# A change to a kernel

A Trainium2 kernel in Tile. Each change is traced through the code before it is run; then its result is given, and at the end why.

## The inputs

From the reference program:

~~~python
D_MODEL = 1024
BATCH = 1
SEQ = 1024
DEPTH = 1
DEC_BATCH = 8
DEC_SEQ = 1
PAST_LEN = 8192
PAGE_SIZE = 128
D_CONV = D_MODEL
CONV_A_WIDTH = 31
D_SSM = D_MODEL
SSM_HEAD_DIM = 64
SSM_HEADS = D_SSM // SSM_HEAD_DIM
SSM_GROUPS = 2
D_STATE = 128
SSM_CONV_WIDTH = 4
SSM_CHUNK = 128
D_XBC = D_SSM + 2 * SSM_GROUPS * D_STATE
D_MIX = D_CONV + D_SSM
D_IN = 2 * D_CONV + D_SSM + D_XBC + SSM_HEADS
D_FF = 2816
FFN_RES_WEIGHT = 0.5
NORM_EPS = 1e-5
kernel_name = "hybrid_conformerconv_ssd_macaron_step"
_first_inputs = setup_inputs
_narrow_inputs = setup_inputs
~~~

The reference program's inputs, by name, type and shape:

~~~text
x_prompt: float32 [1, 1024, 1024]
x_sample: float32 [8, 1, 1024]
state_conv_a: float32 [1, 8, 30, 1024]
state_conv_b: float32 [1, 8, 3, 1536]
state_ssm: float32 [1, 8, 16, 64, 128]
ffn1_norm: float32 [1, 1024]
ffn1_w_gate: float32 [1, 1024, 2816]
ffn1_w_up: float32 [1, 1024, 2816]
ffn1_w_down: float32 [1, 2816, 1024]
mix_norm: float32 [1, 1024]
w_in: float32 [1, 1024, 4624]
conv_dw_w: float32 [1, 31, 1024]
conv_dw_b: float32 [1, 1024]
conv_ln_g: float32 [1, 1024]
conv_ln_b: float32 [1, 1024]
ssm_conv_w: float32 [1, 4, 1536]
ssm_conv_b: float32 [1, 1536]
ssm_dt_bias: float32 [1, 16]
ssm_a_log: float32 [1, 16]
ssm_d: float32 [1, 16]
ssm_norm: float32 [1, 1024]
w_out: float32 [1, 2048, 1024]
ffn2_norm: float32 [1, 1024]
ffn2_w_gate: float32 [1, 1024, 2816]
ffn2_w_up: float32 [1, 1024, 2816]
ffn2_w_down: float32 [1, 2816, 1024]
final_norm: float32 [1024]
~~~

## The kernel

This version passes the check below. Parts that the changes do not touch are left out, as marked.

~~~python
import numpy as np
import concourse.bass as bass
import concourse.tile as tile
from concourse import mybir
F32 = mybir.dt.float32
F32R = mybir.dt.float32r
I32 = mybir.dt.int32
AF = mybir.ActivationFunctionType
ALU = mybir.AluOpType
P = 128
D_ = 1024
KT = 8
FF = 2816
NFT = FF // P
# ... lines 15 to 17 left out
WA = 31
WB = 4
EPS = 1e-5
NPR = 512
# ... lines 22 to 28 stand in the diff
_o = 0
for _n, _w in (
    ("ffn1_norm", 8), ("mix_norm", 8), ("ffn2_norm", 8), ("final_norm", 8),
    ("dw_w", 8 * WA), ("dw_b", 8), ("ln_g", 8), ("ln_b", 8),
    ("sc_w", 12 * WB), ("sc_b", 12), ("ssm_norm", 8), ("dskip", 8),
    ("dt_bias", 16), ("a_log", 16),
):
    _V[_n] = (_o, _w)
    _o += _w
# ... lines 38 to 43 stand in the diff
    n = 1
    for d in x.shape[1:]:
        n *= d
    return n
# ... lines 48 to 53 stand in the diff
        t, e = self.ready[name]
        return t + (eng.own if e is eng else LATENCY)
# ... lines 56 to 69 stand in the diff
    def note(self, eng, reads, write, cost):
        self.settle(reads, write)
        s = max(eng.t, self.used.get(write, 0.0), self.at(write, eng))
        for r in reads:
            s = max(s, self.at(r, eng))
        e = s + cost
        eng.t = eng.free(s, e)
        self.ready[write] = (e, eng)
        for r in reads:
            self.used[r] = max(self.used.get(r, 0.0), e)
    def can(self, eng, names, now, tol, but=None):
        if eng.t > now + eng.ahead:
            return False
        lim = max(eng.t, now) + tol if eng.ahead else now - MARGIN
        for q in self.late:
            if q is but:
                break
            if q[2] in names:
                return False
        return all(self.at(n, eng) <= lim for n in names)
    def pump(self, now):
        again = True
        while again:
            again = False
# ... lines 94 to 100 stand in the diff
    def __init__(self, clk, eng, cost, own, ahead):
        self.clk, self.eng, self.cost, self.own, self.ahead, self.t = clk, eng, cost, own, ahead, 0.0
    def free(self, s, e):
        return e
    def __getattr__(self, op):
        f = getattr(self.eng, op)
        def call(*a, **k):
            aps = [x for x in (*a, *k.values()) if hasattr(x, "shape")]
            out = k["out"] if "out" in k else a[0]
            self.clk.note(self, [named(x) for x in aps if x is not out], named(out), self.cost(op, aps, k))
            return f(*a, **k)
        return call
class Queue(Eng):
    line = 0.0
    def free(self, s, e):
        return s + 0.5
def cost_v(op, aps, k):
    return 0.07 + (0.0062 if op == "reciprocal" else 0.00104) * max(size(x) for x in aps) + 0.06 * any(hasattr(k.get(q), "shape") for q in ("scalar", "scalar1"))
class CostS:
    def __init__(self):
        self.table = None
    def __call__(self, op, aps, k):
        c = 0.095 + 0.00083 * size(k["out"]) + 0.0935 * sum(hasattr(k.get(q), "shape") for q in ("scale", "bias"))
# ... lines 124 to 138 left out
def body(tc, xt0, xt1, vec, tri, eye, hexp, wgu1, wgu2,
# ... lines 140 to 142 left out
    PS = bass.MemoryType.PSUM
    cons = tc.alloc_tile_pool(name="cons", bufs=1)
    wp = tc.alloc_tile_pool(name="wp", bufs=3)
# ... lines 146 to 148 left out
    pm = tc.alloc_tile_pool(name="pm", bufs=4, space=PS)
    px = tc.alloc_tile_pool(name="px", bufs=4, space=PS)
    dr = tc.alloc_tile_pool(name="dr", bufs=1, space=bass.MemoryType.DRAM)
    clk = Clock()
    V = Eng(clk, nc.vector, cost_v, 0.12, AHEAD_V)
    S = Eng(clk, nc.scalar, CostS(), 0.05, AHEAD_S)
    T = Eng(clk, nc.tensor, cost_t, 0.0, 0.0)
    D = Queue(clk, nc.sync, cost_d, 0.0, 0.0)
    A = Queue(clk, nc.scalar, cost_d, 0.0, 0.0)
    G = nc.gpsimd
    uid = [0]
    def store(out, in_):
        clk.defer(D, [in_], out, lambda: D.dma_start(out=out, in_=in_))
    def need(eng, *tiles, banks=0):
        return eng, [named(t) for t in tiles], banks
    def slot(n=SLOT, dt=F32, nm="s"):
        uid[0] += 1
        t = sp.tile([P, SLOT], dt, tag="slot", name=f"{nm}{uid[0]}")
        return t[:, :n]
    def tiny(n, nm="t", dt=F32, bufs=None):
        uid[0] += 1
        return tp.tile([P, n], dt, tag=f"tiny{nm}", name=f"{nm}{uid[0]}", bufs=bufs)
    banks = [[0.0, None] for _ in range(4)]
    def aux():
        uid[0] += 1
        t = px.tile([P, 512], F32, tag="aux", name=f"aux{uid[0]}")
        min((q for q in banks if q[1] is None), key=lambda q: q[0])[1] = t
        return t
    def drop(t):
        q = next(q for q in banks if q[1] is t)
        q[0], q[1] = clk.used.get(named(t), 0.0), None
# ... lines 180 to 197 stand in the diff
    def fmm(out, lhsT, rhs):
        T.matmul(out, lhsT, rhs, start=True, stop=True)
    def tr(out, in_, idn):
        T.transpose(out, in_, idn)
    vc = cons.tile([P, NV], F32, name="vc")
    D.dma_start(out=vc[:, :32], in_=vec[:, :32])
    def vv(nm, i=0, w=1):
        o = _V[nm][0] + i
        return vc[:, o:o + w]
# ... lines 207 to 215 left out
    def constants():
        D.dma_start(out=triu, in_=tri)
        D.dma_start(out=wdt_raw, in_=wdt)
        D.dma_start(out=sext[:, :WB - 1], in_=scb)
        yield need(S, wdt_raw)
        w3 = wdt_raw.rearrange("p (k m) -> p k m", k=KT)
        S.activation(out=wdt_hl[:, :, 0], in_=w3, func=AF.Copy)
        yield need(V, wdt_hl)
        V.tensor_tensor(out=wdt_hl[:, :, 1], in0=w3, in1=wdt_hl[:, :, 0].bitcast(F32), op=ALU.subtract)
        yield need(S, vc)
        S.activation(out=aneg, in_=vv("a_log", 0, 16), func=AF.Exp)
        yield need(V, aneg)
        V.tensor_scalar(out=aneg, in0=aneg, scalar1=-1.0, scalar2=None, op0=ALU.mult)
    uctx = cons.tile([P, KT, WA - 1], F32, name="uctx")
    xctx = cons.tile([P, 12, WB - 1], F32, name="xctx")
    hst = [cons.tile([P, 512], F32, name=f"hst{g}") for g in range(2)]
    xsp = [dr.tile([KT, P, NTOK[h]], F32, name=f"xsp{h}") for h in range(2)]
# ... lines 233 to 257 stand in the diff
        for k in range(nk):
            ah, al = acts[k]
            wh = hi[:, k * m:k * m + m]
            wl = lo[:, k * m:k * m + m]
            for j, (ww, aa) in enumerate(((wh, ah), (wh, al), (wl, ah))):
                for q, (c, n) in zip(ps, blocks or BLOCKS[h]):
                    T.matmul(q[:m, :n], ww, aa[:, c:c + n], start=k == 0 and j == 0, stop=k == nk - 1 and j == 2)
            if k % CHUNK == CHUNK - 1:
                run.step()
    def rsqrt_small(v, n):
# ... lines 268 to 270 left out
        V.tensor_scalar(out=t, in0=v.bitcast(I32), scalar1=1, scalar2=None, op0=ALU.logical_shift_right)
        V.tensor_scalar(out=y.bitcast(I32), in0=t, scalar1=-1, scalar2=0x5F3759DF, op0=ALU.mult, op1=ALU.add)
        for _ in range(3):
            V.scalar_tensor_tensor(out=a, in0=y, scalar=-0.5, in1=y, op0=ALU.mult, op1=ALU.mult)
            V.tensor_tensor(out=a, in0=a, in1=v, op=ALU.mult)
            V.scalar_tensor_tensor(out=y, in0=a, scalar=1.5, in1=y, op0=ALU.add, op1=ALU.mult)
        return y
    def rstd_stat(acc, n, dim):
        nch = -(-n // P)
        ps = aux()
# ... lines 281 to 284 left out
        V.tensor_scalar(out=v, in0=ps[:, :nch], scalar1=1.0 / dim, scalar2=EPS, op0=ALU.mult, op1=ALU.add)
        drop(ps)
        return rsqrt_small(v, nch)
    def spread(y, n):
        pb = [aux()]
# ... lines 290 to 295 left out
    def gather(pb, n, out, scale=1.0):
# ... lines 297 to 300 left out
    def rstd_task(acc, n, dim, out):
        yield need(T, acc, banks=1)
        y = rstd_stat(acc, n, dim)
        yield need(T, y, banks=1 + (n > NPR))
        pb = spread(y, n)
        yield need(S, *pb)
        gather(pb, n, out)
    def add_sq(acc, t, first):
# ... lines 309 to 312 left out
        S.activation(out=q, in_=t, func=AF.Square)
        clk.defer(V, [q], acc, lambda: V.tensor_tensor(out=acc, in0=acc, in1=q, op=ALU.add))
    def rms_task(st, h, gname, spill=None):
        n = NTOK[h]
        rs = slot(n, nm="rs")
        yield from rstd_task(st.acc, n, D_, rs)
        hn = []
        last = None
        for k in range(KT + 1):
            if k < KT:
                yield need(V, st.x[k], rs)
                t = slot(n, nm="hn")
                V.scalar_tensor_tensor(out=t, in0=st.x[k][:, :n], scalar=vv(gname, k), in1=rs, op0=ALU.mult, op1=ALU.mult)
                if spill:
                    store(spill[k], st.x[k][:, :n])
                st.x[k] = None
            if last is not None:
                yield need(S, last)
# ... lines 331 to 336 stand in the diff
        while len(st.x) < min(d + 2, KT):
            t = slot(NTOK[h], nm="x")
            D.dma_start(out=t, in_=src[len(st.x)])
# ... lines 340 to 350 stand in the diff
        def gate(f):
# ... lines 352 to 358 stand in the diff
            if late_norm:
                for q, o, r in each(ps, h, t, st.rs):
                    V.tensor_tensor(out=o, in0=q, in1=r, op=ALU.mult)
                S.activation(out=t, in_=t, func=AF.Silu)
            else:
                for q, o in each(ps, h, t):
                    S.activation(out=o, in_=q, func=AF.Silu)
            return ps
        def up(f):
            def go(w):
                cur["u"] = mmt(h)
                mm3(cur["u"], w, st.hn, h, KT)
            def post():
                t = cur.pop(("t", f))
                for q, o in each(cur.pop("u"), h, t):
                    V.tensor_tensor(out=o, in0=o, in1=q, op=ALU.mult)
                if late_norm:
                    V.tensor_tensor(out=t, in0=t, in1=st.rs, op=ALU.mult)
                hs[f] = split(t, h)
# ... lines 378 to 394 stand in the diff
                    add_sq(st.acc, st.x[d], d == 0)
# ... lines 396 to 402 stand in the diff
            c, m = ((0, TAIL), (TAIL, n - TAIL))[b]
            def go(w):
                if b == 0:
                    kept[d] = w
                cur["d"] = [mmt(1)[0]]
                mm3(cur["d"], kept[d], [hs[f0 + i] for i in range(nf)], h, nf, blocks=((c, m),))
            def post():
                o = st.x[d][:, c:c + m]
                V.scalar_tensor_tensor(out=o, in0=cur["d"][0][:, :m], scalar=0.5, in1=o, op0=ALU.mult, op1=ALU.add)
                if d == 0:
                    st.acc = slot(m, nm="acc")
# ... lines 414 to 422 stand in the diff
                out += [gate(done), up(done)]
                done += 1
            if last and gi == len(groups) - 1:
                out += [end(d, b) for b in range(2) for d in range(KT)]
            else:
                out += [down(gi, d) for d in range(KT)]
        return out
    def win_units(h, st, mx):
        def ready():
            return st.hn is not None
        n = NTOK[h]
        cur = {}
        def mmul(m, post):
# ... lines 436 to 442 stand in the diff
                for q, o in each(cur.pop(KT + i), h, sg):
                    S.activation(out=o, in_=q, func=AF.Sigmoid)
            def post_a():
                sg = cur["sg"]
# ... lines 447 to 449 left out
                else:
                    S.activation(out=u[:, :WA - 1], in_=uctx[:, i, :], func=AF.Copy)
                for q, o, r in each(cur.pop(i), h, u[:, WA - 1:], sg):
                    V.tensor_tensor(out=o, in0=r, in1=q, op=ALU.mult)
                if h == 0:
                    S.activation(out=uctx[:, i, :], in_=u[:, NPR:NPR + WA - 1], func=AF.Copy)
                else:
                    store(ca_p[i], u[:, NPR:NPR + WA - 1])
                mx.u.append(u)
            return [mmul(KT + i, post_b), mmul(i, post_a)]
        def dtu():
            def go(w):
                ps = cur["dt"] = mmt(h)
                for k, (ah, al) in enumerate(st.hn):
                    both = wdt_hl[:, k].rearrange("p j m -> p (j m)")
                    for j, (ww, aa) in enumerate(((both, ah), (both[:, :HEADS], al))):
                        for q, (c, w) in zip(ps, BLOCKS[h]):
                            T.matmul(q[:ww.shape[-1], :w], ww, aa[:, c:c + w], start=k == 0 and j == 0,
                                     stop=k == KT - 1 and j == 1)
                    run.step()
            def post():
# ... lines 471 to 477 stand in the diff
                r = slot(SLOT, nm="xr")
                if h == 0:
                    G.memset(r[:, :WB - 1], 0.0)
                else:
                    S.activation(out=r[:, :WB - 1], in_=xctx[:, i, :], func=AF.Copy)
                for q, o in each(ps, h, r[:, WB - 1:]):
                    S.activation(out=o, in_=q, func=AF.Copy)
                if h == 0:
                    S.activation(out=xctx[:, i, :], in_=r[:, NPR:NPR + WB - 1], func=AF.Copy)
                    S.activation(out=sext[:, WB - 1, i, :], in_=r[:, NPR + WB - 1:NPR + WB - 1 + NS], func=AF.Copy)
                else:
                    store(cb_p[i], r[:, NPR:NPR + WB - 1])
                run.add([taps(i, r)], True)
            return mmul(24 + i, post)
        def taps(i, r):
            yield need(S, r)
            y = slot(n, nm="xc")
            S.activation(out=y[:, :NPR], in_=r[:, :NPR], func=AF.Identity, scale=vv("sc_w", i * WB), bias=vv("sc_b", i))
            if h == 0:
                pr = tiny(NS * WB, "cs").rearrange("p (k b) -> p k b", b=NS)
                yield need(V, sext)
                V.tensor_tensor(out=pr, in0=sext[:, :, i], op=ALU.mult,
                                in1=vv("sc_w", i * WB, WB)[:, :, None].to_broadcast([P, WB, NS]))
# ... lines 501 to 504 left out
            for k in range(1, WB):
                yield need(V, y)
                V.scalar_tensor_tensor(out=y[:, :NPR], in0=r[:, k:k + NPR], scalar=vv("sc_w", i * WB + k),
                                       in1=y[:, :NPR], op0=ALU.mult, op1=ALU.add)
            del r
            yield need(S, y)
            S.activation(out=y, in_=y, func=AF.Silu)
# ... lines 512 to 515 left out
        def zu(i):
            def post():
                z = slot(n, nm="z")
                for q, o in each(cur.pop(16 + i), h, z):
                    S.activation(out=o, in_=q, func=AF.Silu)
                store(zsp[h][i], z)
                mx.z += 1
                if i == KT - 1:
                    st.hn = None
            return mmul(16 + i, post)
        out = []
        for i in range(KT):
            out += glu(i)
        out.append(dtu())
# ... lines 530 to 538 stand in the diff
                if j == 0:
                    reload(st, h, xsp[h], d)
                cur["p"] = mmt(h)
                mm3(cur["p"], w, mx.ysh if j else mx.yah, h, KT)
            def post():
                for q, o in each(cur["p"], h, st.x[d]):
                    V.tensor_tensor(out=o, in0=q, in1=o, op=ALU.add)
                if j:
# ... lines 547 to 562 stand in the diff
        nch = NCH + (h == 0)
        w = nch * HEADS
        yield need(T, mx.dtT, banks=1)
        ps = aux()
# ... lines 567 to 576 left out
        V.tensor_tensor(out=c3(x), in0=p4[:, :, 0], op=ALU.add,
                        in1=vv("dt_bias", 0, 16)[:, None, :].to_broadcast([P, nch, HEADS]))
        yield need(V, x)
        V.tensor_tensor(out=c3(x), in0=c3(x), in1=p4[:, :, 1], op=ALU.add)
        drop(ps)
        yield need(V, x)
        e = tl("de")
        V.scalar_tensor_tensor(out=e, in0=x, scalar=-1.0, in1=x, op0=ALU.mult, op1=ALU.max)
        yield need(S, e)
        S.activation(out=e, in_=e, func=AF.Exp, scale=-1.0)
        yield need(V, e)
        q = tl("dq")
        V.tensor_scalar(out=q, in0=e, scalar1=2.0, scalar2=None, op0=ALU.add)
# ... lines 590 to 592 left out
        V.tensor_tensor(out=e, in0=e, in1=q, op=ALU.mult)
        yield need(V, e)
        V.tensor_tensor(out=q, in0=e, in1=e, op=ALU.mult)
        yield need(V, q)
        p = tl("dp")
        V.tensor_scalar(out=p, in0=q, scalar1=1.0 / 17, scalar2=None, op0=ALU.mult)
# ... lines 599 to 601 left out
        V.tensor_scalar(out=x, in0=x, scalar1=0.0, scalar2=None, op0=ALU.max)
        V.scalar_tensor_tensor(out=p, in0=p, scalar=1.0, in1=e, op0=ALU.add, op1=ALU.mult)
        yield need(V, p)
        mx.dt = tl("dt")
        V.scalar_tensor_tensor(out=mx.dt, in0=p, scalar=2.0, in1=x, op0=ALU.mult, op1=ALU.add)
        yield need(V, mx.dt)
        mx.a = tl("da")
        V.tensor_tensor(out=c3(mx.a), in0=c3(mx.dt), op=ALU.mult,
                        in1=aneg[:, None, :].to_broadcast([P, nch, HEADS]))
        mx.dtT = None
        W = NCH * HEADS
        yield need(T, mx.a, banks=1)
# ... lines 614 to 618 left out
        S.activation(out=acsT[:W], in_=ps[:W, :P], func=AF.Copy)
        store(acsd[h].rearrange("c h t -> (c h) t"), acsT[:W])
        mx.cd = tiny(W, "cd", bufs=1)
        S.activation(out=mx.cd, in_=ps[:, P:P + W], func=AF.Copy)
        drop(ps)
        yield need(T, acsT, banks=1)
# ... lines 625 to 627 left out
        mx.acs = tiny(W, "acs", bufs=1)
        S.activation(out=mx.acs, in_=ps[:, :W], func=AF.Copy)
        drop(ps)
        yield need(V, mx.acs)
        mx.dte = tiny(W, "dte", bufs=1)
        V.tensor_tensor(out=mx.dte, in0=mx.cd, in1=mx.acs, op=ALU.subtract)
        yield need(S, mx.dte)
        S.activation(out=mx.dte, in_=mx.dte, func=AF.Exp)
        S.activation(out=mx.cd, in_=mx.cd, func=AF.Exp)
    def ssd_steps(h, mx):
        def loads(k):
# ... lines 639 to 645 left out
            if h or c:
                ee = rp.tile([P, 4, P], F32, tag="ee", name=f"ee{h}{k}")
                for j in range(2):
                    src = acsd[h][c, g * 8:g * 8 + 8].rearrange("(t j) i -> j t i", j=2)[j]
                    D.dma_start(out=ee[j * HD:(j + 1) * HD], in_=src[None].to_broadcast([HD, 4, P]))
            return ab, ee
        def chunk(k, ab, ee):
# ... lines 653 to 709 left out
            src = yp
# ... lines 711 to 721 left out
            else:
                yield need(V, yo, ee)
                src = slot(512, nm="t1")
# ... lines 725 to 746 left out
    def sample_steps(mx):
        n = NTOK[0]
        o = NCH * HEADS
        yield need(T, mx.dt, mx.a, banks=1)
        ps = aux()
        for j, src in enumerate((mx.dt, mx.a)):
# ... lines 753 to 764 left out
        pb = aux()
# ... lines 766 to 769 left out
        S.activation(out=bc[:NS], in_=pb[:NS], func=AF.Copy)
# ... lines 771 to 780 left out
        S.activation(out=da.rearrange("p (t b) -> p t b", t=KT), in_=ps3[:, :, 1], func=AF.Exp)
# ... lines 782 to 789 left out
        todo = [(g, bh, t) for g in range(2) for bh in range(2) for t in range(g * 4, g * 4 + 4)]
# ... lines 791 to 833 left out
        mx.ya = []
# ... lines 835 to 887 left out
        mx.sum = acc
    def ln_steps(h, mx):
# ... lines 890 to 892 left out
        mx.sum = None
        yield need(T, acc, banks=1 + (h == 0))
        mu = slot(n, nm="mu")
        pb = [aux()]
# ... lines 897 to 912 left out
        rs = slot(n, nm="rs")
# ... lines 914 to 921 left out
    def gate_steps(h, mx):
# ... lines 923 to 941 left out
        for g in range(2):
            rs = slot(n, nm="rs")
# ... lines 944 to 948 left out
    def mix_tasks(h, mx, other):
# ... lines 950 to 960 left out
        def gate():
            yield lambda: mx.ssd_done and (h == 1 or mx.sample_done)
            del mx.xs[KT:]
            yield from gate_steps(h, mx)
            mx.gate_done = True
            yield lambda: other.ffns > h and mx.ya_ready
            mx.ysh = []
            for i in range(KT):
                yield need(S, mx.xs[i])
                mx.ysh.append(split(mx.xs[i], h))
                mx.xs[i] = None
            mx.ys_ready = True
# ... lines 973 to 983 left out
    def final_task(st, acc, yt, c, n, direct=False):
        yield need(T, acc, banks=1)
        y = rstd_stat(acc, n, D_)
        yield need(T, y, banks=1 + (n > NPR))
        pb = spread(y, n)
        rs = pb[0][:, :min(n, NPR)]
        if not direct:
            rs = slot(n, nm="rs")
# ... lines 992 to 1001 left out
    class Runner:
        def __init__(self):
            self.tasks = []
            self.first = []
        def add(self, gens, urgent=False):
            (self.first if urgent else self.tasks).extend([None, g] for g in gens)
        def one(self, tol):
            for tasks in (self.first, self.tasks):
                for tk in tasks:
                    q = tk[0]
                    if callable(q) and not q():
                        continue
                    if isinstance(q, tuple) and not (clk.can(q[0], q[1], T.t, tol) and spare(q[2], T.t)):
                        continue
# ... lines 1016 to 1021 left out
        def step(self):
            clk.pump(T.t)
            while self.one(0.0) or self.one(TOL):
                clk.pump(T.t)
        def until(self, ready):
            tries = 0
            while not ready():
                self.step()
# ... lines 1030 to 1070 stand in the diff
        m.dt_done = m.ssd_done = m.sample_done = m.gate_done = m.ya_ready = m.ys_ready = False
    run = Runner()
    def act(fn):
        return ("act", fn)
# ... lines 1075 to 1086 stand in the diff
        sb.x = []
        for k in range(KT):
            t = slot(NTOK[1], nm="x")
            D.dma_start(out=t, in_=xt1[k])
            sb.x.append(t)
    def first_norm_b():
        load_b()
        def go():
            sb.acc = slot(NTOK[1], nm="acc")
            for k in range(KT):
                yield need(S, sb.x[k])
                add_sq(sb.acc, sb.x[k], k == 0)
            yield from rms_task(sb, 1, "ffn1_norm")
        run.add([go()])
    prog = f1a[:6] + [act(first_norm_b)] + f1a[6:] + [start_norm(sa, 0, "mix_norm")] + f1b[:LEAD]
    prog += [act(lambda: run.add(mix_tasks(0, mx[0], sb)))] + win_units(0, sa, mx[0])
# ... lines 1103 to 1112 stand in the diff
        sa.rs = slot(n, nm="rs")
        sa.late = True
        raw = wp.tile([P, 1024], F32, tag="raw", name="wr0", bufs=RAWS)
# ... lines 1116 to 1130 stand in the diff
            sa.hn.append(split_scaled(sa.x[k], 0, vv("ffn1_norm", k)))
            if k < 2:
                c = slice(k * 512, (k + 1) * 512)
                S.activation(out=hi[:, c], in_=raw[:, c], func=AF.Copy)
                V.tensor_tensor(out=lo[:, c], in0=raw[:, c], in1=hi[:, c].bitcast(F32), op=ALU.subtract)
            if k > 1:
                clk.settle([named(sa.acc)], None)
                add_sq(sa.acc, sa.x[k - 2], k == 2)
        ws = {0: (hi, lo), 1: parts(1, raws.pop(1))}
        for k in (KT - 2, KT - 1):
            add_sq(sa.acc, sa.x[k], False)
        clk.settle([named(ws[1][1])], None)
        clk.settle([named(sa.acc)], None)
        def first_norm():
            yield from rstd_task(sa.acc, n, D_, sa.rs)
# ... lines 1146 to 1184 stand in the diff
SAMPLE_LATE = True
CHUNK = 1
AHEAD_V = 1.3
AHEAD_S = 1.3
# ... lines 1189 to 1191 left out
def prep(inputs):
# ... lines 1193 to 1196 left out
    def tT(a):
        return np.ascontiguousarray(a.T.reshape(-1, P, a.shape[0]))
# ... lines 1199 to 1201 left out
    def cols(v):
        return v.reshape(-1, P).T
    parts = [cols(g[n]) for n in ("ffn1_norm", "mix_norm", "ffn2_norm", "final_norm")]
    parts.append(g["conv_dw_w"].T.reshape(KT, P, WA).transpose(1, 0, 2).reshape(P, -1))
    parts += [cols(g[n]) for n in ("conv_dw_b", "conv_ln_g", "conv_ln_b")]
    parts.append(g["ssm_conv_w"].T.reshape(12, P, WB).transpose(1, 0, 2).reshape(P, -1))
    parts += [cols(g["ssm_conv_b"]), cols(g["ssm_norm"]), cols(np.repeat(g["ssm_d"], HD))]
# ... lines 1209 to 1216 left out
    for i in (1, 2):
        gt = ktile(g[f"ffn{i}_w_gate"])
        up = ktile(g[f"ffn{i}_w_up"])
        d[f"wgu{i}"] = np.ascontiguousarray(np.stack([gt, up], 2))
        d[f"wd{i}"] = ktile(g[f"ffn{i}_w_down"])
    d["win"] = ktile(g["w_in"][:, :36 * P])
    wdt = g["w_in"][:, 36 * P:]
    d["wdt"] = np.ascontiguousarray(wdt.reshape(KT, P, HEADS).transpose(1, 0, 2).reshape(P, -1))
    d["wout"] = ktile(g["w_out"]).reshape(KT, P, 2, 1024)
# ... lines 1226 to 1229 left out
OUTS = {
    "yt0": (KT, P, NTOK[0]), "yt1": (KT, P, NTOK[1]),
# ... lines 1232 to 1234 left out
def post(r):
    y0 = r["yt0"].reshape(D_, -1).T
    y1 = r["yt1"].reshape(D_, -1).T
    c = np.ascontiguousarray
    return (
        c(np.concatenate([y0[:NPR], y1], 0)[None]),
        c(y0[NPR:][:, None, :]),
        c(r["ca_p"].reshape(D_, WA - 1).T[None, None]),
        c(r["cb_p"].reshape(-1, WB - 1).T[None, None]),
        c(r["st_p"].T.reshape(HEADS, HD, P)[None, None]),
        c(r["ca_s"].reshape(D_, WA - 1, NS).transpose(2, 1, 0)[None]),
        c(r["cb_s"].transpose(3, 1, 2, 0).reshape(NS, WB - 1, -1)[None]),
        c(r["st_s"].transpose(2, 1, 0, 3).reshape(NS, HEADS, HD, P)[None]),
    )
# ... lines 1249 to 1255 stand in the diff
        args[k] = nc.dram_tensor(k, a.shape, mybir.dt.from_np(a.dtype), kind="ExternalInput").ap()
    for k, s in OUTS.items():
        args[k] = nc.dram_tensor(k, s, F32, kind="ExternalOutput").ap()
    with tile.TileContext(nc) as tc:
        body(tc, **args)
    r = _run(nc, [arrays], core_ids=[0])
    return post({k: np.array(r.results[0][k]) for k in OUTS})
~~~

## The check

Each version is built for the chip and then run in the instruction-level simulator with its race detector on. The run must end, and the outputs must be finite and agree with the reference within bounds. A version can fail by a data race, a semaphore race, a deadlock, NaN or inf, wrong values, a read of memory that it has not written, or a refusal by the build. The simulator fills memory that was never written with NaN and refuses most reads of bytes that still belong to an earlier tile. Tile gives a tile its slot at its first write; tiles of one tag take their slots in the order in which the code first writes them, while other ready work may be reordered; a deadlock over slots is found when the kernel is built.

## Change 1, to the kernel above

~~~diff
--- before.py
+++ after.py
@@ -22,7 +22,7 @@
 NTOK = (NPR + NS, NPR)
 BLOCKS = (((0, 260), (260, 260)), ((0, 512),))
 GROUPS = (6, 5, 5, 6)
-GROUPS_LAST = (6, 6, 6, 4)
+GROUPS7 = (3, 4, 4, 4, 3, 4)
 SLOT = 552
 NCH = 4
 _V = {}
@@ -38,6 +38,11 @@
 NV = _o
 class State:
     pass
+class Unit:
+    def __init__(self, src, cols, go, post, ready, own=False, fill=None, free=None):
+        self.src, self.cols, self.go, self.post, self.ready = src, cols, go, post, ready
+        self.own, self.fill, self.free = own, fill, free
+        self.rings = 1 if fill else 2 * (src is not None and not own)
 def named(x):
     return (getattr(x, "tensor", None) or x).name
 def size(x):
@@ -48,6 +53,7 @@
 class Clock:
     def __init__(self):
         self.ready, self.used, self.late = {}, {}, []
+        self.count, self.turn = 0, None
     def at(self, name, eng):
         if name not in self.ready:
             return 0.0
@@ -56,14 +62,18 @@
     def reuse(self, new, old):
         self.used[named(new)] = max(self.used.get(named(old), 0.0), self.ready.get(named(old), (0.0,))[0])
     def defer(self, eng, reads, write, fn):
-        self.late.append((eng, [named(r) for r in reads], named(write), fn))
+        self.late.append((eng, [named(r) for r in reads], named(write), fn, self.count))
+        self.count += 1
+    def emit(self, q):
+        was, self.turn = self.turn, q[4]
+        q[3]()
+        self.turn = was
     def settle(self, reads, write):
         i = 0
         while i < len(self.late):
-            eng, r, w, fn = self.late[i]
-            if w in reads or w == write or write in r:
-                self.late.pop(i)
-                fn()
+            _, r, w, _, at = self.late[i]
+            if (w in reads or w == write or write in r) and (self.turn is None or at < self.turn):
+                self.emit(self.late.pop(i))
                 i = 0
             else:
                 i += 1
@@ -94,7 +104,7 @@
             for q in self.late:
                 if self.can(q[0], q[1] + [q[2]], now, 0.0, q):
                     self.late.remove(q)
-                    q[3]()
+                    self.emit(q)
                     again = True
                     break
 class Eng:
@@ -180,18 +190,15 @@
     def spare(n, now):
         return sum(q[1] is None and q[0] <= now for q in banks) >= n
     mms = []
+    def bank():
+        uid[0] += 1
+        t = pm.tile([P, 512], F32, tag="mm", name=f"mm{uid[0]}")
+        if len(mms) >= 4:
+            clk.reuse(t, mms.pop(0))
+        mms.append(t)
+        return t
     def mmt(h, side=False):
-        uid[0] += 1
-        if side:
-            return [aux() for _ in BLOCKS[h]]
-        out = []
-        for b in range(len(BLOCKS[h])):
-            t = pm.tile([P, 512], F32, tag="mm", name=f"mm{uid[0]}_{b}")
-            if len(mms) >= 4:
-                clk.reuse(t, mms.pop(0))
-            mms.append(t)
-            out.append(t)
-        return out
+        return [aux() if side else bank() for _ in BLOCKS[h]]
     def each(ps, h, *tiles):
         for q, (c, n) in zip(ps, BLOCKS[h]):
             yield (q[:, :n], *(t[:, c:c + n] for t in tiles))
@@ -233,25 +240,19 @@
     zsp = [dr.tile([KT, P, NTOK[h]], F32, name=f"zsp{h}") for h in range(2)]
     acsd = [dr.tile([NCH, HEADS, P], F32, name=f"acsd{h}") for h in range(2)]
     bcd = dr.tile([4, NS, P], F32, name="bcd")
-    def split(t, h):
-        n = NTOK[h]
+    def split(t, h, n=None):
+        n = n or NTOK[h]
         hi = slot(n, F32R, "hi")
         lo = slot(n, F32R, "lo")
         S.activation(out=hi, in_=t[:, :n], func=AF.Copy)
         clk.defer(V, [t, hi], lo, lambda: V.tensor_tensor(out=lo, in0=t[:, :n], in1=hi.bitcast(F32), op=ALU.subtract))
         return hi, lo
-    def split_scaled(t, h, scale, late=False):
+    def split_scaled(t, h, scale):
         n = NTOK[h]
         hi = slot(n, F32R, "hi")
         lo = slot(n, F32R, "lo")
         S.activation(out=hi, in_=t[:, :n], func=AF.Copy, scale=scale)
-        def rest():
-            V.scalar_tensor_tensor(out=lo, in0=t[:, :n], scalar=scale, in1=hi.bitcast(F32), op0=ALU.mult,
-                                   op1=ALU.subtract)
-        if late:
-            clk.defer(V, [t, hi], lo, rest)
-        else:
-            rest()
+        V.scalar_tensor_tensor(out=lo, in0=t[:, :n], scalar=scale, in1=hi.bitcast(F32), op0=ALU.mult, op1=ALU.subtract)
         return hi, lo
     def mm3(ps, w, acts, h, nk, m=P, blocks=None):
         hi, lo = w
@@ -331,6 +332,35 @@
                 hn.append(split(last, h))
             last = t
         st.hn = hn
+    def norm7(st, h, gname, rs, whole):
+        n = NTOK[h]
+        m = n // 2
+        st.hn7, tt = [None] * KT, []
+        for k in range(KT // 2):
+            ts = []
+            for j in (k, k + KT // 2):
+                yield need(V, st.x[j], rs)
+                t = slot(n, nm="hn")
+                V.scalar_tensor_tensor(out=t, in0=st.x[j][:, :n], scalar=vv(gname, j), in1=rs, op0=ALU.mult, op1=ALU.mult)
+                yield need(S, t)
+                st.hn7[j] = split(t, h, n if whole or j > k else m)
+                ts.append(t)
+            up, dn = ts
+            a, b = slot(n, nm="t12"), slot(n, nm="t34")
+            yield need(V, up, dn)
+            V.tensor_tensor(out=a[:, :m], in0=up[:, m:], in1=up[:, :m], op=ALU.subtract)
+            V.tensor_tensor(out=b[:, :m], in0=dn[:, m:], in1=up[:, m:], op=ALU.subtract)
+            yield need(V, a)
+            V.tensor_tensor(out=a[:, m:], in0=dn[:, m:], in1=a[:, :m], op=ALU.subtract)
+            yield need(V, a)
+            V.tensor_tensor(out=b[:, m:], in0=dn[:, :m], in1=a[:, m:], op=ALU.subtract)
+            both = []
+            for t in (a, b):
+                yield need(S, t)
+                both.append(split(t, h))
+            tt.append(both)
+            del ts, up, dn, a, b, t
+        st.tt = tt
     def reload(st, h, src, d):
         if d == 0:
             st.x = []
@@ -340,11 +370,11 @@
             st.x.append(t)
     def always():
         return True
-    def ffn_units(h, st, wgu, wd, late_norm=False, rows=None, last=None):
-        groups = GROUPS_LAST if last else GROUPS
+    def ffn_units(h, st, wgu, wd, late_norm=False, rows=None, last=None, plain=None):
+        groups = GROUPS if plain is None else GROUPS7
         starts = [sum(groups[:g]) for g in range(len(groups))]
         def ready():
-            return st.hn is not None and st.normed
+            return st.hn is not None
         n = NTOK[h]
         hs = {}
         cur = {}
@@ -352,7 +382,7 @@
             def go(w, side=False):
                 cur["g", f] = mmt(h, side)
                 mm3(cur["g", f], w, st.hn, h, KT)
-            return (wgu[f][:, 0, :], 1024, go, lambda: post_gate(f), ready)
+            return Unit(wgu[f][:, 0, :], 1024, go, lambda: post_gate(f), ready)
         def post_gate(f):
             t = cur["t", f] = slot(n, nm="sg")
             ps = cur.pop(("g", f))
@@ -378,17 +408,21 @@
                 if f == NFT - 1:
                     st.hn = None
                     st.ffns += 1
-            return (wgu[f][:, 1, :], 1024, go, post, ready)
+            return Unit(wgu[f][:, 1, :], 1024, go, post, ready)
         def down(gi, d):
             f0, nf = starts[gi], groups[gi]
             def go(w):
                 if rows is not None and gi == 0:
                     reload(st, h, rows, d)
-                cur["d"] = mmt(h)
+                side = cur["side"] = plain is not None and h == 0 and spare(2, T.t)
+                cur["d"] = mmt(h, side)
                 mm3(cur["d"], w, [hs[f0 + i] for i in range(nf)], h, nf)
             def post():
                 for q, o in each(cur["d"], h, st.x[d]):
                     V.scalar_tensor_tensor(out=o, in0=q, scalar=0.5, in1=o, op0=ALU.mult, op1=ALU.add)
+                if cur["side"]:
+                    for q in cur["d"]:
+                        drop(q)
                 if gi == len(groups) - 1:
                     if d == 0:
                         st.acc = slot(n, nm="acc")
@@ -396,7 +430,7 @@
                 if d == KT - 1:
                     for i in range(nf):
                         hs.pop(f0 + i)
-            return (wd[d][:, f0 * P:(f0 + nf) * P], nf * P, go, post, always)
+            return Unit(wd[d][:, f0 * P:(f0 + nf) * P], nf * P, go, post, always)
         kept = {}
         def end(d, b):
             f0, nf = starts[-1], groups[-1]
@@ -414,9 +448,115 @@
                 add_sq(st.acc, o, d == 0)
                 if d == KT - 1 and b == 0:
                     last(c, m)
-            return (None if b else wd[d][:, f0 * P:(f0 + nf) * P], nf * P, go, post, always, True)
+            return Unit(None if b else wd[d][:, f0 * P:(f0 + nf) * P], nf * P, go, post, always, own=True)
+        def seven(f):
+            m = n // 2
+            c = {}
+            def prod(j, pb, new):
+                def acts():
+                    if j in (1, 2, 3):
+                        o = m if j == 3 else 0
+                        return [[t[:, o:o + m] for t in st.hn7[k + 4 * (j > 1)]] for k in range(4)]
+                    o = m if j in (4, 6) else 0
+                    return [[t[:, o:o + m] for t in both[j in (4, 7)]] for both in st.tt]
+                def go(w):
+                    if new:
+                        c[pb] = bank()
+                    hi, lo = w
+                    for k, (ah, al) in enumerate(acts()):
+                        wh, wl = hi[:, k * P:(k + 1) * P], lo[:, k * P:(k + 1) * P]
+                        for i, (ww, aa) in enumerate(((wh, ah), (wh, al), (wl, ah))):
+                            T.matmul(c[pb][:, :m], ww, aa, start=new and k + i == 0, stop=k == 3 and i == 2,
+                                     skip_group_check=True)
+                        run.step()
+                return go
+            def add(a, b, op=ALU.subtract):
+                t = slot(512, nm="ws")
+                clk.defer(V, [a, b], t, lambda: V.tensor_tensor(out=t, in0=a, in1=b, op=op))
+                return t
+            def fill(j):
+                def go(raw):
+                    if j == 1:
+                        c["g"] = raw
+                    if j == 5:
+                        g, u = c["g"], raw
+                        c["u"] = u
+                        c[5] = add(u[:, :512], u[:, 512:], ALU.add)
+                        c[6] = add(c[5], g[:, :512])
+                        c[3] = add(g[:, 512:], c[6])
+                        c[7] = add(g[:, :512], u[:, :512])
+                        mine[4].free = [c[7]]
+                    if j in (1, 2):
+                        return c["g"][:, (j - 1) * 512:j * 512]
+                    return c.pop("u")[:, 512:] if j == 4 else c.pop(j)
+                return go
+            def copy(pb, nm, o):
+                if nm not in c:
+                    c[nm] = slot(2 * m, nm=nm)
+                S.activation(out=c[nm][:, o:o + m], in_=c[pb][:, :m], func=AF.Copy)
+            def post(j):
+                if j == 1:
+                    copy("x", "pa", 0)
+                elif j == 5:
+                    copy("y", "pa", m)
+                elif j == 2:
+                    c["t"] = slot(n, nm="sg")
+                    V.tensor_tensor(out=c["t"][:, :m], in0=c.pop("z")[:, :m], in1=c["pa"][:, :m], op=ALU.add)
+                elif j == 6:
+                    copy("x", "pb", 0)
+                elif j == 3:
+                    t = c["t"]
+                    V.tensor_tensor(out=t[:, m:], in0=c.pop("y")[:, :m], in1=c["pb"][:, :m], op=ALU.add)
+                    S.activation(out=t, in_=t, func=AF.Silu)
+                elif j == 7:
+                    V.tensor_tensor(out=c["pb"][:, m:], in0=c["x"][:, :m], in1=c.pop("pa")[:, m:], op=ALU.add)
+                else:
+                    t = c.pop("t")
+                    V.tensor_tensor(out=t[:, :m], in0=t[:, :m], in1=c.pop("x")[:, :m], op=ALU.mult)
+                    V.tensor_tensor(out=t[:, m:], in0=t[:, m:], in1=c.pop("pb")[:, m:], op=ALU.mult)
+                    hs[f] = split(t, h)
+                    c.clear()
+                    if f == NFT - 1:
+                        st.hn = st.hn7 = st.tt = None
+                        st.ffns += 1
+            def unit(j, pb, new=False):
+                src = {1: wgu[f][:, 0, :], 5: wgu[f][:, 1, :]}.get(j)
+                return Unit(src, 1024, prod(j, pb, new), lambda: post(j), lambda: st.tt is not None, fill=fill(j))
+            mine = {1: unit(1, "x", True), 5: unit(5, "y", True), 2: unit(2, "z", True), 6: unit(6, "x"),
+                    3: unit(3, "y"), 7: unit(7, "x"), 4: unit(4, "x")}
+            return mine
+        def sevens():
+            out, todo, old = [], [], None
+            ends = {f0 + nf - 1: gi for gi, (f0, nf) in enumerate(zip(starts, groups))}
+            def downs(k):
+                for _ in range(min(k, len(todo))):
+                    out.append(todo.pop(0))
+            for f in range(plain, NFT):
+                u = seven(f)
+                out.append(u[1])
+                if old:
+                    out.append(old[7])
+                out.extend((u[5], u[2]))
+                if old:
+                    out.append(old[4])
+                    if f - 1 in ends:
+                        todo += [down(ends[f - 1], d) for d in range(KT)]
+                out.extend((u[6], u[3]))
+                left = min(e for e in ends if e >= f) - f + 1
+                downs(-(-len(todo) // left))
+                old = u
+            out.append(old[7])
+            downs(len(todo))
+            return out + [old[4]]
         out = []
         done = 0
+        if plain is not None:
+            for f in range(plain):
+                out += [gate(f), up(f)]
+            out += sevens()
+            if last:
+                return out + [end(d, b) for b in range(2) for d in range(KT)]
+            return out + [down(len(groups) - 1, d) for d in range(KT)]
         for gi, (f0, nf) in enumerate(zip(starts, groups)):
             want = min(NFT, f0 + nf + 1)
             while done < want:
@@ -436,7 +576,7 @@
             def go(w):
                 cur[m] = mmt(h)
                 mm3(cur[m], w, st.hn, h, KT)
-            return (win[m], 1024, go, post, ready)
+            return Unit(win[m], 1024, go, post, ready)
         def glu(i):
             def post_b():
                 sg = cur["sg"] = slot(n, nm="sig")
@@ -471,7 +611,7 @@
                 mx.dtT = slot(n, nm="dtT")
                 for q, o in each(cur.pop("dt"), h, mx.dtT):
                     S.activation(out=o[:2 * HEADS], in_=q[:2 * HEADS], func=AF.Copy)
-            return (None, 0, go, post, ready)
+            return Unit(None, 0, go, post, ready)
         def xbc(i):
             def post():
                 ps = cur.pop(24 + i)
@@ -530,9 +670,8 @@
         out += [xbc(i) for i in range(12)]
         out += [zu(i) for i in range(KT)]
         return out
-    def wout_units(h, st, mx, late_norm=None):
+    def wout_units(h, st, mx):
         n = NTOK[h]
-        hn = []
         cur = {}
         def unit(d, j):
             def go(w):
@@ -547,16 +686,12 @@
                     if d == 0:
                         st.acc = slot(n, nm="acc")
                     add_sq(st.acc, st.x[d], d == 0)
-                    if late_norm:
-                        hn.append(split_scaled(st.x[d], h, vv(late_norm, d), True))
                 if d == KT - 1:
-                    if j and late_norm:
-                        st.hn, st.normed = hn, False
                     if j:
                         mx.ysh = None
                     else:
                         mx.yah = None
-            return (wout[d][:, j, :], 1024, go, post, lambda: (mx.ya_ready, mx.ys_ready)[j])
+            return Unit(wout[d][:, j, :], 1024, go, post, lambda: (mx.ya_ready, mx.ys_ready)[j])
         return [unit(d, j) for j in range(2) for d in range(KT)]
     def dt_steps(h, mx):
         n = NTOK[h]
@@ -1030,41 +1165,54 @@
                 T.t += 0.1
                 tries += 1
                 assert tries < 10000, (self.first, self.tasks)
-    raws_used, parts_used = [], []
+    raws_used, parts_used = [], dict(hi=[], lo=[])
     def weights(i):
-        src, cols = units[i][0], units[i][1]
-        if src is None:
-            return None
+        u = units[i]
         raw = wp.tile([P, 1024], F32, tag="raw", name=f"wr{i}", bufs=RAWS)
         if len(raws_used) >= RAWS:
             old = raws_used.pop(0)
             clk.reuse(raw, old)
         raws_used.append(raw)
-        D.dma_start(out=raw[:, :cols], in_=src)
+        D.dma_start(out=raw[:, :u.cols], in_=u.src)
         return raw
     def parts(i, raw):
+        u = units[i]
+        if u.fill:
+            a = u.fill(raw)
+            w = ring("hi" if halves[0] % 2 else "lo", f"ww{i}")
+            halves[0] += 1
+            hi, lo = w[:, :512], w[:, 512:]
+            clk.defer(S, [a], hi, lambda: S.activation(out=hi, in_=a, func=AF.Copy))
+            def rest():
+                V.tensor_tensor(out=lo, in0=a, in1=hi.bitcast(F32), op=ALU.subtract)
+                if u.free:
+                    clk.settle([named(t) for t in u.free], None)
+                    held[0] -= 2
+            clk.defer(V, [a, hi], lo, rest)
+            return hi, lo
         if raw is None:
             return None
-        cols = units[i][1]
-        if len(units[i]) > 5:
+        cols = u.cols
+        if u.own:
             hi, lo = slot(cols, F32R, "wh"), slot(cols, F32R, "wl")
         else:
-            hi, lo = ring_parts(i)
+            hi, lo = ring("hi", f"wh{i}"), ring("lo", f"wl{i}")
         S.activation(out=hi[:, :cols], in_=raw[:, :cols], func=AF.Copy)
-        clk.defer(V, [raw, hi], lo, lambda: V.tensor_tensor(out=lo[:, :cols], in0=raw[:, :cols],
-                                                            in1=hi[:, :cols].bitcast(F32), op=ALU.subtract))
+        def last():
+            V.tensor_tensor(out=lo[:, :cols], in0=raw[:, :cols], in1=hi[:, :cols].bitcast(F32), op=ALU.subtract)
+            held[0] -= 1
+        clk.defer(V, [raw, hi], lo, last)
         return hi, lo
-    def ring_parts(i):
-        hi = wp.tile([P, 1024], F32R, tag="hi", name=f"wh{i}")
-        lo = wp.tile([P, 1024], F32R, tag="lo", name=f"wl{i}")
-        if len(parts_used) >= 3:
-            for t, old in zip((hi, lo), parts_used.pop(0)):
-                clk.reuse(t, old)
-        parts_used.append((hi, lo))
-        return hi, lo
+    halves, held = [0], [2]
+    def ring(tag, nm):
+        t = wp.tile([P, 1024], F32R, tag=tag, name=nm)
+        if len(parts_used[tag]) >= 3:
+            clk.reuse(t, parts_used[tag].pop(0))
+        parts_used[tag].append(t)
+        return t
     sa, sb = State(), State()
     sa.ffns = sb.ffns = 0
-    sa.normed = sb.normed = True
+    sa.tt = sb.tt = None
     mx = [State(), State()]
     for m in mx:
         m.u, m.xs, m.xn, m.z, m.dtT = [], [None] * 12, 0, 0, None
@@ -1075,12 +1223,12 @@
     f1a = ffn_units(0, sa, wgu1, wd1, late_norm=True)
     f1b = ffn_units(1, sb, wgu1, wd1, rows=xt1)
     f2a = ffn_units(0, sa, wgu2, wd2, rows=xsp[0])
-    f2b = ffn_units(1, sb, wgu2, wd2, late_norm=True,
+    f2b = ffn_units(1, sb, wgu2, wd2, plain=0,
                     last=lambda c, m: run.add([final_task(sb, sb.acc, yt1, c, m)]))
     def late_norm_b():
         rs = slot(NTOK[1], nm="rs")
         yield from rstd_task(sb.acc, NTOK[1], D_, rs)
-        sb.rs, sb.normed = rs, True
+        yield from norm7(sb, 1, "ffn2_norm", rs, False)
     def start_norm(st, h, g):
         return act(lambda: run.add([rms_task(st, h, g, spill=xsp[h])], True))
     def load_b():
@@ -1103,10 +1251,10 @@
     prog += f1b[LEAD:]
     prog += [start_norm(sb, 1, "mix_norm")] + wout_units(0, sa, mx[0])
     prog += [start_norm(sa, 0, "ffn2_norm"), act(lambda: run.add(mix_tasks(1, mx[1], sa)))] + win_units(1, sb, mx[1])
-    prog += f2a[:-8] + wout_units(1, sb, mx[1], "ffn2_norm")
+    prog += f2a[:-8] + wout_units(1, sb, mx[1])
     prog += [act(lambda: run.add([late_norm_b()], True))] + f2a[-8:]
     prog += [act(lambda: run.add([final_task(sa, sa.acc, yt0, 0, NTOK[0])]))] + f2b
-    units = [u for u in prog if u[0] is None or not isinstance(u[0], str)]
+    units = [u for u in prog if isinstance(u, Unit)]
     with tc.manual_schedule():
         n = NTOK[0]
         sa.acc, sa.x, sa.hn = slot(n, nm="acc"), [slot(n, nm="x") for _ in range(KT)], []
@@ -1116,15 +1264,17 @@
         hi = wp.tile([P, 1024], F32R, tag="hi", name="wh0")
         lo = wp.tile([P, 1024], F32R, tag="lo", name="wl0")
         raws_used.append(raw)
-        parts_used.append((hi, lo))
+        parts_used["hi"].append(hi)
+        parts_used["lo"].append(lo)
         S.activation(out=dummy, in_=ones[:, :1], func=AF.Copy)
         for k in range(KT):
             D.dma_start(out=sa.x[k], in_=xt0[k])
             if k < 2:
-                D.dma_start(out=raw[:, k * 512:(k + 1) * 512], in_=units[0][0][:, k * 512:(k + 1) * 512])
+                D.dma_start(out=raw[:, k * 512:(k + 1) * 512], in_=units[0].src[:, k * 512:(k + 1) * 512])
             if k == 4:
                 raws = {1: weights(1)}
         raws[2] = weights(2)
+        loaded = 2
         D.dma_start(out=ident, in_=eye)
         D.dma_start(out=vc[:, 32:], in_=vec[:, 32:])
         for k in range(KT):
@@ -1146,39 +1296,49 @@
             sa.late = False
             yield from constants()
         run.add([first_norm()], True)
-        i = 0
+        i, made = 0, 1
         for u in prog:
-            if isinstance(u[0], str):
+            if isinstance(u, tuple):
                 u[1]()
                 continue
             if ws[i] is not None:
                 clk.settle([named(ws[i][1])], None)
-            for j in range(max(raws, default=i + 2) + 1, min(i + RAWS + 1, len(units))):
-                raws[j] = weights(j)
-            if i + 2 < len(units):
-                ws[i + 2] = parts(i + 2, raws.pop(i + 2))
-            run.until(u[4])
+            while True:
+                j = loaded + 1
+                while j < len(units) and units[j].src is None:
+                    j += 1
+                if j < len(units) and held[0] < (RAWS if units[j].fill else RAWS - 1):
+                    raws[j], loaded = weights(j), j
+                    held[0] += 1
+                    continue
+                j = made + 1
+                if j < len(units) and j <= i + 6 and (j <= loaded or units[j].src is None) and (
+                        sum(v.rings for v in units[i:j + 1]) <= 6):
+                    ws[j], made = parts(j, raws.pop(j, None)), j
+                    continue
+                break
+            run.until(u.ready)
             if i == 2:
-                u[2](ws.pop(i), True)
+                u.go(ws.pop(i), True)
                 run.until(lambda: not sa.late)
                 for v in units[:2]:
-                    v[3]()
-                for q in u[3]():
+                    v.post()
+                for q in u.post():
                     drop(q)
             else:
-                u[2](ws.pop(i))
+                u.go(ws.pop(i))
                 if i > 2:
-                    u[3]()
+                    u.post()
             i += 1
         run.until(lambda: not run.tasks and not run.first)
         clk.settle([named(yt1)], None)
         for _ in final_task(sb, sb.acc, yt1, TAIL, NTOK[1] - TAIL, direct=True):
             pass
         while clk.late:
-            clk.late.pop(0)[3]()
+            clk.emit(clk.late.pop(0))
     for p_ in (dr, px, pm, tp, rp, sp, wp, cons):
         p_.release()
-SLOTS = 63
+SLOTS = 70
 LEAD = 4
 RAWS = 4
 TAIL = 256
@@ -1249,7 +1409,7 @@
 def kernel(**inputs):
     import concourse.bacc as _bacc
     from concourse.bass_utils import run_bass_kernel_spmd as _run
-    nc = _bacc.Bacc("TRN2", target_bir_lowering=False, num_devices=1)
+    nc = _bacc.Bacc("TRN2", target_bir_lowering=False, num_devices=1, dynamic_dma_scratch_size=1024)
     arrays = {k: np.ascontiguousarray(v) for k, v in prep(inputs).items()}
     args = {}
     for k, a in arrays.items():
~~~

### Trace

1. Hunks in order.
- Constants: `GROUPS7 = (3, 4, 4, 4, 3, 4)` replaces `GROUPS_LAST`. A `Unit` class carries `rings`.
- `Clock`: each deferred entry gets a number, and `emit` sets `turn`.
- PSUM: `bank()` makes one "mm" tile, and `mmt` uses it.
- `split` takes a width. `split_scaled` loses its late form.
- `norm7` fills `hn7` and `tt` in tag "slot".
- `ffn_units` gains `plain`, `seven` and `sevens`, with banks x, y, z and ring halves of 512 columns.
- `wout_units` drops its late norm.
- Weight loading: `held`, `halves`, per-tag `ring`, and a lookahead loop.
- `SLOTS` goes from 63 to 70, and `dynamic_dma_scratch_size=1024` is added.

2. Algebra of the seven products. Let G1, G2, U1, U2 be the K halves of gate and up; let L1, R1 (`up`) and L2, R2 (`dn`) be the token halves, m = 256.
- Weight sums: c5 = U1+U2, c6 = c5−G1, c3 = G2−c6, c7 = G1−U1.
- Activations: a[:m] = R1−L1, a[m:] = R2−a[:m], b[:m] = R2−R1, b[m:] = L2−a[m:].
- Gate left: M1+M2 = G1·L1+G2·L2.
- Gate right: bank y holds M5+M3, and pb holds M1+M6. The Winograd form is M1+M6+M5+M3, so it matches.
- Up right: x after product 7 plus pa[m:] = M1+M6+M7+M5. Up left: x after product 4 is M1+M6+M7−U2·T4, and b[m:] already holds −T4. The signs agree.

3. Operand selection. For j=1, `hn7[k]` at o=0; j=2, `hn7[k+4]` at 0; j=3, `hn7[k+4]` at m. For 5, 6, 7 and 4 it takes a left, a right, b left, b right. Is a narrow split read too far? `n if whole or j > k else m` narrows only indices 0..3, and those are read at 0:256 by product 1 alone. This closes.

4. PSUM bits. Bank x is opened by `start=new and k + i == 0` in product 1, then 6, 7 and 4 run with start False. Could another group's start clear its bits? x, y, z and the down tile are separate full-bank tiles. The PSUM page of the Trainium skill says a start clears only its own 2 KiB bank, and engine reads leave the bits alone. The mid-group copy to pa is ordered by Tile against product 6. Each vector instruction here has at most one PSUM input: z with pa, y with pb, x with pa, x with t. Legal.

5. "mm" has 4 slots. Code order at f: x_f, old 7, y_f, z_f, old 4, 6, 3, downs. At z_f, live are x_old, x_f, y_f, z_f = 4. After post 3 only x_f remains, so a down tile fits; at f+1 the count is again 4. Does x_f outliving younger tiles block? Slots come from freed ones, and long-lived `st.x` tiles already sit among short ones in tag "slot". This closes.

6. Deferred writes. In a fill, hi and lo share one name. Settling before `go` pops the hi entry first, since it is earlier; its own `note` cannot emit the later lo entry because of `at < self.turn`. Then lo is emitted. For c7, `clk.settle([...u.free])` runs inside rest 4, whose number is higher, so c7's add is emitted. Can c3's add, which reads g, come after g is counted free? parts(4) needs at most 6 rings. From i = product 3 the window 3, 1', 7, 5', 2', 4 is exactly 6, and product 3's operand was settled at that i. From product 6 it would be 7. The g reads precede the release.

7. Raw slots. `held` starts at 2 for raw 1 and raw 2. In sevens g_f, u_f, g', u' give 4, the limit for fills. A down unit needs `held < 3`: once old 4 is settled only g_f and u_f remain, so one down loads. At its own i at the latest its lo is settled and held is 2 again. After the last down, g' and u' bring it to 4; the next source waits until product 4 subtracts 2. At f=0 there are no downs, so g_1 and u_1 load directly. At the end, one `end` raw loads at held 2. `ws[i+1]` therefore always exists.

8. Ring slots, 3 hi and 3 lo. The window sum is at most 6 including i. Consecutive fills alternate tags and a plain unit takes one of each, so 6 rings give 3 and 3, and an odd 5 gives 3 and 2. At i=0: units 0, 1, 2 = 6. No overfill.

9. "slot" peaks against 70.
- During A's last downs: sa.x 8, hs 12, sb.x 8, sa.acc and rs 2, hn7 16, tt 16, up/dn/a/b 4, a square 1 = 67. The four `ws` slots arrive only from d=6 (window 2+2+1+1). Together with the final norm pair they could reach about 70, if rs and up/dn have not gone; these are read out before the last splits, so the real sum is lower.
- Middle of B: x, hn7 and tt 40, hs at most 14, t/pa/pb 3, ws about 5: 62.
- Around f=21: 40+12+3+1, plus up to four own pairs, 8: 64. After product 4, 32 come free and the `kept` tiles need 16.
This margin is thin only at the first point, where the interleave depends on the clock's estimates.

10. Space. Slots add 7·2208 = 15456 bytes. The scratch shrinks from 16384 to 1024, if its figure is bytes per partition, which gives 15360: net 96 bytes more. Other pools have lines left out, so the total cannot be formed. The DMAs printed go through `nc.sync` or `nc.scalar`, and the SBUF page ties the scratch to the software path, so shrinking it harms nothing visible.

11. Remaining edits. `sb.tt` starts None and `run.until(u.ready)` holds product 1 until `norm7` ends. `wout` no longer writes `hn`, and no printed reader of `normed` remains. `end` uses a last group of 4: 512 columns within the 552 of a slot. For `dtu`, `parts` returns None as before. On i == 2 `post_gate` returns the aux tiles that are dropped.

12. Weighing. The algebra, the bits, the bank count, the raws and the rings all close. The riskiest new access is product 6 accumulating into bank x after its copy, closed by `start=new and k + i == 0`. What stays open is the slot count near 70 while `norm7` overlaps A's last downs, and the 96 bytes of space. Neither is shown to fail, so a pass is forecast.

Verdict before the run: it passes the check (chance of passing: 77 in 100).

### Result

The version passed the check. It also gave the right result on a Trainium2 chip.

## Why change 1 passed

A near version deadlocked:

~~~text
DeadlockException: Deadlock detected!
Tile wr531_22575 (needed by I-22576, InstDMACopy from kernel.py::122) is waiting for a slot of tag 'raw' of pool 'wp' (bufs=4); all of that tag's slots are held by wr519_22365, wr528_22533, wr529_22568, wr530_22570.
If the tiles on a line above must be live at the same time, raise bufs= for their tag or give some of them another tag.
  line 1412, in kernel: with tile.TileContext(nc) as tc:
~~~

From that version to this one (the hunks that bear on the fault; 2 others are left out):

~~~diff
--- before.py
+++ after.py
@@ -40,8 +40,7 @@
     pass
 class Unit:
-    def __init__(self, src, cols, go, post, ready, own=False, fill=None, free=1):
+    def __init__(self, src, cols, go, post, ready, own=False, fill=None, free=None):
         self.src, self.cols, self.go, self.post, self.ready = src, cols, go, post, ready
-        self.own, self.fill = own, fill
-        self.free = free if fill else int(src is not None)
+        self.own, self.fill, self.free = own, fill, free
         self.rings = 1 if fill else 2 * (src is not None and not own)
 def named(x):
@@ -487,4 +486,5 @@
                         c[3] = add(g[:, 512:], c[6])
                         c[7] = add(g[:, :512], u[:, :512])
+                        mine[4].free = [c[7]]
                     if j in (1, 2):
                         return c["g"][:, (j - 1) * 512:j * 512]
@@ -1184,5 +1184,10 @@
             hi, lo = w[:, :512], w[:, 512:]
             clk.defer(S, [a], hi, lambda: S.activation(out=hi, in_=a, func=AF.Copy))
-            clk.defer(V, [a, hi], lo, lambda: V.tensor_tensor(out=lo, in0=a, in1=hi.bitcast(F32), op=ALU.subtract))
+            def rest():
+                V.tensor_tensor(out=lo, in0=a, in1=hi.bitcast(F32), op=ALU.subtract)
+                if u.free:
+                    clk.settle([named(t) for t in u.free], None)
+                    held[0] -= 2
+            clk.defer(V, [a, hi], lo, rest)
             return hi, lo
         if raw is None:
@@ -1194,8 +1199,10 @@
             hi, lo = ring("hi", f"wh{i}"), ring("lo", f"wl{i}")
         S.activation(out=hi[:, :cols], in_=raw[:, :cols], func=AF.Copy)
-        clk.defer(V, [raw, hi], lo, lambda: V.tensor_tensor(out=lo[:, :cols], in0=raw[:, :cols],
-                                                            in1=hi[:, :cols].bitcast(F32), op=ALU.subtract))
+        def last():
+            V.tensor_tensor(out=lo[:, :cols], in0=raw[:, :cols], in1=hi[:, :cols].bitcast(F32), op=ALU.subtract)
+            held[0] -= 1
+        clk.defer(V, [raw, hi], lo, last)
         return hi, lo
-    halves = [0]
+    halves, held = [0], [2]
     def ring(tag, nm):
         t = wp.tile([P, 1024], F32R, tag=tag, name=nm)
@@ -1301,6 +1308,7 @@
                 while j < len(units) and units[j].src is None:
                     j += 1
-                if j < len(units) and held < (RAWS if units[j].fill else RAWS - 1):
-                    raws[j], loaded, held = weights(j), j, held + 1
+                if j < len(units) and held[0] < (RAWS if units[j].fill else RAWS - 1):
+                    raws[j], loaded = weights(j), j
+                    held[0] += 1
                     continue
                 j = made + 1
@@ -1308,5 +1316,4 @@
                         sum(v.rings for v in units[i:j + 1]) <= 6):
                     ws[j], made = parts(j, raws.pop(j, None)), j
-                    held -= units[j].free
                     continue
                 break
~~~

The easiest place to break is tag `raw`, which has 4 slots. A raw tile keeps its slot until its last reader is written, and readers are deferred: the `lo` subtractions, and in a seven-product unit also the `hi` copies and the sums `c[5]`, `c[6]`, `c[3]` and `c[7]`, of which `c[7]` reads both raws directly.

In the near version `held -= units[j].free` ran as soon as `parts` had returned, with the `lo` subtraction still waiting in `clk.late`. The count said a slot was free. `weights` then wrote the next `D.dma_start` ahead of the read that would free one. The message shows that state: wr531 wants a slot while wr519, wr528, wr529 and wr530 hold all four. That wr519 is a gate or up raw with a deferred reader still unwritten is likely; the message does not say which read.

Here `held[0] -= 1` stands in `last` after the subtraction, and `held[0] -= 2` in `rest` after it. Before the latter, `clk.settle([named(t) for t in u.free], None)` writes out the `c[7]` sum, which reads both raws. `held[0] < (RAWS if units[j].fill else RAWS - 1)` therefore counts a raw as held until its last read has been written.

The rule, a tile waits for a slot of its tag while other tiles hold all of them, comes from the message and the check's text.

The trace in hindsight. Steps 6 and 7 decided it: `c7` is settled before the release, and `held` reaches 4 and falls by 2 only with product 4. They describe the order that keeps the loads within four slots, though without contrasting it with a release as soon as `parts` has returned. The recounts hold: 67 slots in step 9, 15456 − 15360 = 96 bytes in step 10, window 6 in step 6. The result settles the two doubts left open in step 12: tag `slot` suffices with 70 and the space fits. Step 10 rested on left-out pools and an assumed meaning of the scratch figure.

To carry over. Where a hand count limits loads into a tag and the reads are deferred, check that the count drops when the last read of each tile is written, sums over two tiles included, and not when that read is queued.
